# A change to a kernel

A Trainium2 kernel in Tile. Each change is traced through the code before it is run; then its result is given, and at the end why.

## The inputs

From the reference program:

~~~python
D_MODEL = 1024
BATCH = 1
SEQ = 1024
DEPTH = 1
GRID_W = 64
D_MIX = D_MODEL
D_CONV = D_MIX // 2
D_ATTN = D_MIX - D_CONV
HEAD_DIM = 64
N_HEADS = D_ATTN // HEAD_DIM
CONV_WIDTH = 31
NA_ROWS = 8
NA_COLS = 16
D_FF = -(-8 * D_MODEL // (3 * 256)) * 256
D_IN = 2 * D_CONV + 3 * D_ATTN
EPS = 1e-6
kernel_name = "hybrid_conformer_conv_neighbourhood_attn_block"
_drawn_inputs = setup_inputs
def setup_inputs(seed: int = 0) -> dict:
    key = jax.random.key(seed)
    ks = jax.random.split(key, 16)
    f32 = jnp.float32
    n = lambda k, shape, s: (jax.random.normal(k, shape, f32) * s).astype(f32)
    return {
        "x": n(ks[0], (BATCH, SEQ, D_MODEL), 1.0),
        "norm1_g": 1.0 + n(ks[1], (DEPTH, D_MODEL), 0.02),
        "w_in": n(ks[2], (DEPTH, D_MODEL, D_IN), D_MODEL ** -0.5),
        "q_norm_g": 1.0 + n(ks[3], (DEPTH, HEAD_DIM), 0.02),
        "k_norm_g": 1.0 + n(ks[4], (DEPTH, HEAD_DIM), 0.02),
        "rpb": n(ks[5], (DEPTH, N_HEADS, 2 * NA_ROWS - 1, 2 * NA_COLS - 1), 0.1),
        "dw_kernel": n(ks[6], (DEPTH, CONV_WIDTH, D_CONV), CONV_WIDTH ** -0.5),
        "dw_bias": n(ks[7], (DEPTH, D_CONV), 0.02),
        "conv_ln_g": 1.0 + n(ks[8], (DEPTH, D_CONV), 0.02),
        "conv_ln_b": n(ks[9], (DEPTH, D_CONV), 0.02),
        "w_out": n(ks[10], (DEPTH, D_MIX, D_MODEL), D_MIX ** -0.5),
        "norm2_g": 1.0 + n(ks[11], (DEPTH, D_MODEL), 0.02),
        "w_gate": n(ks[12], (DEPTH, D_MODEL, D_FF), D_MODEL ** -0.5),
        "w_up": n(ks[13], (DEPTH, D_MODEL, D_FF), D_MODEL ** -0.5),
        "w_down": n(ks[14], (DEPTH, D_FF, D_MODEL), D_FF ** -0.5),
    }
def setup_inputs(seed=0):
    import zlib
    import numpy as np
    out = dict(_drawn_inputs(seed))
    spreads = {}
    factors = {'norm1_g': 5.151,
     'q_norm_g': 8.0,
     'k_norm_g': 8.0,
     'rpb': 5.783,
     'dw_bias': 11.391,
     'conv_ln_g': 19.796,
     'conv_ln_b': 19.197,
     'norm2_g': 4.093}
    for name, (base, spread) in spreads.items():
        noise = np.random.default_rng([zlib.crc32(name.encode()), seed]).standard_normal(out[name].shape)
        drawn = base * np.exp(spread * noise) if base else spread * noise
        out[name] = __import__('jax').numpy.asarray(drawn.astype(out[name].dtype))
    for name, factor in factors.items():
        out[name] = (out[name] * factor).astype(out[name].dtype)
    return out
~~~

## The kernel

This version passes the check below. Parts that the changes do not touch are left out, as marked.

~~~python
import numpy as np
import concourse.bass as bass
import concourse.tile as tile
from concourse import bacc, bass_utils, mybir
F32 = mybir.dt.float32
F32R = mybir.dt.float32r
I32 = mybir.dt.int32
AF = mybir.ActivationFunctionType
OP = mybir.AluOpType
PSUM = bass.MemoryType.PSUM
P = 128
D = 1024
S = 1024
KB = D // P
DC = 512
NH = 8
HD = 64
CW = 31
FF = 2816
FB = FF // P
EPS = 1e-6
NEG = -1e30
GW = 64
AR = 12
SIDE = ((16, 17, 18, 19, 20, 21, 22),) * 2 + ((16, 17, 18, 19, 20, 21, 22, 23, 24),) + (tuple(range(16, 28)),)
WIN = ((0, 24, 8), (8, 32, 0), (24, 32, 0), (40, 24, 0))
def layout(v):
# ... lines 28 to 38 left out
    par = np.concatenate([
# ... lines 40 to 43 left out
        f["conv_ln_b"].reshape(4, P).T,
        np.concatenate([f["q_norm_g"]] * 2)[:, None],
        np.concatenate([f["k_norm_g"]] * 2)[:, None],
    ], axis=1)
    out = {
        "x": f["x"],
        "x2": f["x"].reshape(2, 8, 4, 16, 2, 4, P).transpose(0, 5, 6, 4, 2, 1, 3).reshape(2, 4, P, 1024),
        "xt": f["x"].T.reshape(4, 2, P, 2, 512).transpose(3, 0, 2, 1, 4),
        "ag": ag.reshape(8, P, KB * P),
# ... lines 53 to 62 left out
def body(tc, a):
    from contextlib import ExitStack
    with ExitStack() as ctx:
        build(ctx, tc, a)
def build(ctx, tc, a):
    nc = tc.nc
    pe, act, dve, pool = nc.tensor, nc.scalar, nc.vector, nc.gpsimd
    sb = ctx.enter_context(tc.tile_pool(name="sb", bufs=1))
    ps = ctx.enter_context(tc.tile_pool(name="ps", bufs=1, space=PSUM))
    ctx.enter_context(tc.manual_schedule())
    dr = ctx.enter_context(tc.tile_pool(name="dr", bufs=1, space=bass.MemoryType.DRAM))
    def T(tag, shape, bufs, name, dt=F32):
        return sb.tile(shape, dt, tag=tag, bufs=bufs, name=name)
    def G(name, dt=F32):
        return T("G", [P, 1024], 22, name, dt)
    def R(name):
        return T("R", [P, 1024], 3, name)
    def H(name, dt=F32):
        return T("H", [P, 4096], 6, name, dt)
    def ST(name, dt=F32):
        return T("st", [P, 512], 5, name, dt)
    def SM(name, n=8):
        return T("sm", [P, 8], 16, name)[:, :n]
    def lr(w):
        return w[:, :512], w[:, 512:]
    def mm(name):
        return ps.tile([P, 512], F32, tag="mm", bufs=4, name=name)
    def tp(name):
        return ps.tile([P, 512], F32, tag="tp", bufs=2, name=name)
    def cv(name):
        return ps.tile([P, 1024], F32, tag="cv", bufs=1, name=name)
    def split(hi, lo, src, sub=(pool,)):
        act.copy(hi, src)
        n = src.shape[-1] // len(sub)
        for i, eng in enumerate(sub):
            sl = slice(i * n, (i + 1) * n)
            eng.tensor_tensor(*[w[..., sl] for w in (lo, src, hi.bitcast(F32))], OP.subtract)
    def mac(acc, l, r, start, stop):
        (lh, ll), (rh, rl) = l, r
        pe.matmul(acc, lh, rh, start=start, stop=False, skip_group_check=True)
        pe.matmul(acc, lh, rl, start=False, stop=False, skip_group_check=True)
        pe.matmul(acc, ll, rh, start=False, stop=stop, skip_group_check=True)
    woven = []
    def weave():
        if woven:
            woven.pop(0)()
    def unravel():
        while woven:
            weave()
    chunks, raws = [], {}
    pos = [0, 0]
    pending = []
    def want(src, name, dst, sub=(pool,), more=None):
        chunks.append((src, name, dst, sub, more))
    def add():
        if pending:
            pool.dma_start(*pending.pop(0), accum_op=OP.add)
    def issue():
        if pos[0] < len(chunks):
            src, name, _, _, more = chunks[pos[0]]
            raws[pos[0]] = R(name + "r")
            d = raws[pos[0]]
            if len(src.shape) == 3:
                d = d.rearrange("p (k m) -> p k m", k=src.shape[1])
            nc.sync.dma_start(d, src)
            if more is not None:
                pending.append((d, more))
            pos[0] += 1
    def take(n=1, ahead=True):
        for _ in range(n):
            i = pos[1]
            while pos[0] <= i:
                issue()
            _, _, dst, sub, _ = chunks[i]
            hi, lo = dst()
            split(hi, lo, raws.pop(i), sub)
            pos[1] += 1
            if ahead and pos[0] < i + 4:
                issue()
    def take_parts(jobs, n=4, sub=pool):
        i = pos[1]
        hi, lo = chunks[i][2]()
        w = 1024 // n
        def part(o):
            sl = slice(o, o + w)
            split(hi[:, sl], lo[:, sl], raws[i][:, sl], (sub,))
            if o + w == 1024:
                raws.pop(i)
                issue()
        pos[1] += 1
        jobs.extend(lambda o=o: part(o) for o in range(0, 1024, w))
    def g_pair(name, into):
        def dst():
            hl = (G(name + "h", F32R), G(name + "l", F32R))
            into.append(hl)
            return hl
        return dst
# ... lines 160 to 169 left out
    BLK = {"B11": 0, "B12": 1, "B21": 2, "B22": 3}
    SUM = {"P3": ("B12", "B22"), "P4": ("P2", "B21")}
    pw = {(w, n): dr.tile([P, 2048], F32, name=w + n) for w in ("w4", "g4") for n in ("P1", "P2")}
    wq = {}
    def block(w, n):
        return pw[w, n] if n in ("P1", "P2") else a[w][BLK[n]]
    def sum_step(w, n, m):
        if m in ("B12", "P1"):
            nc.scalar.dma_start(pw[w, n], block(w, m))
        else:
            pool.dma_start(pw[w, n], block(w, m), accum_op=OP.add, max_dma_last_dim=2048)
    at_step = {n + k: (w, *args) for k, w in enumerate(("w4", "g4"))
               for n, args in ((5, ("P1", "B12")), (8, ("P1", "B11")), (24, ("P2", "P1")), (32, ("P2", "B22")))}
    def wq_dst(n, j):
        def dst():
            if j == 0:
                wq[n] = H(f"w{n}", F32R)
            return [wq[n][:, o + j * 1024:o + j * 1024 + 1024] for o in (0, 2048)]
        return dst
    for n in ("B11", "P3", "P4", "P2", "P1", "B21", "B22"):
        for j in range(2):
            src, *more = [block("w4", m)[64 * j:64 * j + 64].rearrange("r (h e) -> (r h) e", h=2) for m in SUM.get(n, (n,))]
            want(src, f"{n}{j}", wq_dst(n, j), more=more[0] if more else None)
    hT = [[H(f"hT{h}{w}", F32R).rearrange("p (k s) -> p k s", s=512) for w in range(2)] for h in range(2)]
    x_t, xr = {}, {}
    FIRST, SECOND, ALL = slice(0, 256), slice(256, 512), slice(0, 512)
    def load_x(t):
        x_t[t] = G(f"x{t}")
        nc.sync.dma_start(x_t[t], a["x"][t * P:(t + 1) * P, :])
    def load_xt(h, kp, sl):
        if (h, kp) not in xr:
            xr[h, kp] = G(f"xt{h}{kp}").rearrange("p (k s) -> p k s", s=512)
        nc.sync.dma_start(xr[h, kp][:, :, sl], a["xt"][h, kp][:, :, sl])
    for kp in range(4):
        load_xt(0, kp, FIRST)
        if kp < 3:
            issue()
    ones = ST("ones")[:, :P]
    ident = T("ident", [P, P], 1, "ident")
    par = T("par", [P, 146], 1, "par")
# ... lines 210 to 213 left out
    qg, kg = par[:, 144:145], par[:, 145:146]
    eps = T("eps", [P, 1], 1, "eps")
    dve.memset(eps, EPS)
    warm = SM("warm", 1)
    act.activation(warm, eps, AF.Sqrt)
    pool.memset(ones, 1.0)
    pool.affine_select(ident, ones, pattern=[[-1, P]], compare_op=OP.is_equal, fill=0.0,
                       base=0, channel_multiplier=1)
    qgs = T("qgs", [P, 1], 1, "qgs")
    dve.tensor_scalar(qgs, qg, HD ** -0.5, None, op0=OP.mult)
    t1 = [dr.tile([NH, 16, 15, ncol], F32, name=f"t1{ty}") for ty, ncol in enumerate((24, 32, 24))]
    tf = {(rh, ty): dr.tile([8, 16, NH, AR * t1[ty].shape[-1]], F32, name=f"tf{rh}{ty}")
          for rh in range(2) for ty in range(3)}
    def rstd_of(ss, scale, name):
        n = ss.shape[-1]
        sd = SM(name + "d", n)
        act.activation(sd, ss, AF.Sqrt, bias=eps, scale=scale)
        r = SM(name + "r", n)
        dve.reciprocal(r, sd)
        return r
    r1 = T("r1", [P, 8], 1, "r1")
    def h_split(h, k, sl):
        src = xr[h, k // 2][:, k % 2, sl]
        hi, lo = [w[:, k, sl] for w in hT[h]]
        act.activation(hi, src, AF.Copy, scale=g1[:, k:k + 1])
        dve.scalar_tensor_tensor(lo, src, g1[:, k:k + 1], hi.bitcast(F32), OP.mult, OP.subtract)
    def bn_sum(t, ss=None):
        st, mv = T("bn", [P, 2, 6], 2, f"sb{t}"), SM(f"sv{t}", 2)
        ss = SM(f"s1{t}", 1) if ss is None else ss
        for i in range(2):
            dve.bn_stats(st[:, i], x_t[t][:, i * 512:(i + 1) * 512])
        dve.bn_aggr(mv, st)
        dve.scalar_tensor_tensor(ss, mv[:, 0:1], mv[:, 0:1], mv[:, 1:2], OP.mult, OP.add)
        return ss, 1.0
    def sq_sum(t):
        ss = SM(f"s1{t}", 1)
        act.activation(cv(f"j{t}"), x_t[t], AF.Square, accum_out=ss)
        return ss, 1.0 / D
    def stats1(t):
        ss, scale = (bn_sum if t % 2 else sq_sum)(t)
        sd = SM(f"sd1{t}", 1)
        act.activation(sd, ss, AF.Sqrt, bias=eps, scale=scale)
        dve.reciprocal(r1[:, t:t + 1], sd)
    rb = []
    def r_rows(h):
        if not rb:
            rb.append(G("rb"))
        pt = tp(f"rb{h}")
        for i in range(4):
            pe.transpose(pt[:, i * P:(i + 1) * P], r1[:, 4 * h + i:4 * h + i + 1].to_broadcast([P, P]), ident)
        dve.tensor_copy(rb[0][:, h * 512:(h + 1) * 512], pt)
    def nat(n, t):
        z = mm(f"z{n}{t}")
        h, o = divmod(t * P, 512)
        for k in range(KB):
            mac(z, [q[:, k, o:o + P] for q in hT[h]],
                [q[:, (k % 2) * 512:(k % 2) * 512 + 512] for q in wn[n][k // 2]], k == 0, k == KB - 1)
            weave()
        return z
    u = []
    def span(t):
        lo, hi = max(0, 15 - t), min(S, S + 15 - t)
        return slice(lo, hi), slice(lo + t - 15, hi + t - 15)
    def conv_taps():
        for c in range(4):
# ... lines 279 to 281 left out
            acc = cv(f"cv{c}")
            dve.tensor_scalar(acc, uc, dwk[:, c, 15:16], dwb[:, c:c + 1], op0=OP.mult, op1=OP.add)
            yield True
            for t in range(CW):
                if t != 15 and t not in SIDE[c]:
                    o, i = span(t)
                    dve.scalar_tensor_tensor(acc[:, o], uc[:, i], dwk[:, c, t:t + 1], acc[:, o], OP.mult, OP.add)
                    yield True
            for _ in range(2 * len(SIDE[c])):
# ... lines 291 to 295 left out
    def side_taps():
        for c in range(4):
# ... lines 298 to 302 left out
            for n, t in enumerate(SIDE[c]):
                o, i = span(t)
                if n == 0:
                    pool.memset(pa[:, S - 1:], 0.0)
                    act.activation(pa[:, o], uc[:, i], AF.Copy, scale=dwk[:, c, t:t + 1])
                else:
                    pr = G(f"pr{c}{t}")
                    act.activation(pr[:, o], uc[:, i], AF.Copy, scale=dwk[:, c, t:t + 1])
                    pool.tensor_tensor(pa[:, o], pa[:, o], pr[:, o], OP.add)
                aside[c][1] = n == len(SIDE[c]) - 1
                yield
    sides = side_taps()
    def side():
        next(sides, None)
    conv = conv_taps()
    def pump(n):
        for _ in range(n):
            if not next(conv, False):
                return
    qT, kT = H("qT").rearrange("p (c s) -> p c s", s=S), H("kT").rearrange("p (c s) -> p c s", s=S)
    def head_sq(n, t, z):
        sq, ss = ST(f"sq{n}{t}"), SM(f"s{n}{t}")
        r = r1[:, t:t + 1]
        if n == 0 or t < 4:
            act.activation(sq, z, AF.Square, scale=r)
            if n == 0:
                pump(1)
            dve.tensor_reduce(ss, sq.rearrange("p (h d) -> p h d", d=HD), mybir.AxisListType.X, OP.add)
        else:
            for h in range(NH):
                act.activation(sq[:, h * HD:(h + 1) * HD], z[:, h * HD:(h + 1) * HD], AF.Square, scale=r,
                               accum_out=ss[:, h:h + 1])
        sd = SM(f"d{n}{t}")
        act.activation(sd, ss, AF.Sqrt, bias=eps, scale=1.0 / HD)
        return sd
    def head_scale(n, t, z, sd):
        r = SM(f"r{n}{t}")
        dve.reciprocal(r, sd)
        dve.tensor_scalar(r, r, r1[:, t:t + 1], None, op0=OP.mult)
        zn = ST(f"zn{n}{t}")
        dve.tensor_tensor(zn.rearrange("p (h d) -> p h d", d=HD), z.rearrange("p (h d) -> p h d", d=HD),
                          r[:, :, None].to_broadcast([P, NH, HD]), OP.mult)
        return zn
    def head_T(n, t, zn):
        pt = tp(f"zt{n}{t}")
        for c in range(4):
            pe.transpose(pt[:, c * P:(c + 1) * P], zn[:, c * P:(c + 1) * P], ident)
        if n == 0:
            q5 = qT.rearrange("p c (h b i j) -> p c h b i j", h=2, b=4, j=16)
            p5 = pt.rearrange("p (c i b j) -> p c i b j", c=4, i=2, j=16)
            for i in range(2):
                act.activation(q5[:, :, t // 4, :, 2 * (t % 4) + i, :], p5[:, :, i], AF.Copy, scale=qgs)
        else:
            act.activation(kT[:, :, t * P:(t + 1) * P], pt.rearrange("p (c s) -> p c s", s=P), AF.Copy, scale=kg)
    vd = dr.tile([S, 512], F32, name="vd")
    def value_out(t, z):
        vs = ST(f"vs{t}")
        act.activation(vs, z, AF.Copy, scale=r1[:, t:t + 1])
        nc.scalar.dma_start(vd[t * P:(t + 1) * P, :], vs)
    pend = []
    n_steps = [0]
    def step(post=None, n_taps=4):
        n_steps[0] += 1
        if n_steps[0] in at_step:
            sum_step(*at_step[n_steps[0]])
        todo = pend[:]
        pend.clear()
        if post is not None:
            pend.append(post)
        behind()
# ... lines 373 to 377 left out
    def head_post(n, t, z):
        def f(n_taps):
            sd = head_sq(n, t, z)
            pump(1 if n == 0 else 2)
            zn = head_scale(n, t, z, sd)
            pump(1)
            woven.extend([lambda: None] * 7)
            woven.append(lambda: head_T(n, t, zn))
            if n == 0:
                side()
        return f
    def glu_step(c, h, part, accs, extra=None):
        acc = accs[part] = mm(f"gl{c}{h}{part}")
        w = [q.rearrange("p (k m) -> p k m", m=P) for q in wag[1 - part, c][0]]
# ... lines 392 to 396 left out
        def gate(n_taps):
            sg = accs["sg"] = ST(f"sg{c}{h}")
            row = rb[0][:, h * 512:(h + 1) * 512]
            dve.tensor_tensor(sg, acc, row, OP.mult)
            act.activation(sg, sg, AF.Sigmoid)
            dve.tensor_tensor(sg, sg, row, OP.mult)
            pump(n_taps - 1)
        def val(n_taps):
            if h == 0:
                u.append([G(f"u{c}"), False])
            dve.tensor_tensor(u[c][0][:, h * 512:(h + 1) * 512], acc, accs["sg"], OP.mult)
            u[c][1] = h == 1
            pump(3)
# ... lines 410 to 414 left out
        def fill1(ty):
            n = 15 * t1[ty].shape[-1]
            nc.sync.dma_start(t1[ty].rearrange("h j u b -> (h j) (u b)"), neg[:, :n])
        def fill2(rh, ty):
            n = 3 * AR * t1[ty].shape[-1] if ty != 1 else 2 * AR * 32
            for o in range(0, NH * AR * t1[ty].shape[-1], n):
                w = min(n, NH * AR * t1[ty].shape[-1] - o)
                nc.sync.dma_start(tf[rh, ty].rearrange("i j h c -> (i j) (h c)")[:, o:o + w], neg[:, :w])
        def run(ty, j):
            b0, shift = ((max(j - 8, 0), 15), (j, 7), (min(j, 8), 7))[ty]
            o = b0 - j + shift
            nc.sync.dma_start(t1[ty][:, j, :, b0:b0 + 16], a["rpb"][:, :, o:o + 16])
        def rows_of(rh, ty, i):
            ncol = t1[ty].shape[-1]
            a0 = max(i - 4, 0) if rh == 0 else min(i, 4)
            u0 = a0 - i + (7 if rh == 0 else 3)
            nc.sync.dma_start(tf[rh, ty][i, :, :, a0 * ncol:(a0 + 8) * ncol],
                              t1[ty][:, :, u0:u0 + 8, :].rearrange("h j u b -> j h (u b)"))
# ... lines 433 to 441 left out
    def behind(n=6):
        for _ in range(n):
            if aside_dma:
                aside_dma.pop(0)()
    def project(n, t, post):
        z = nat(n, t)
        step(post(n, t, z))
# ... lines 449 to 475 left out
    stats1(3)
    take(1, False)
    for q in range(4):
        load_xt(1, q, ALL)
    project(1, 3, head_post)
    for t in range(4, 8):
        load_x(t)
    take(1)
    r_rows(0)
    for k in range(4):
# ... lines 486 to 488 left out
    for k in range(4, KB):
        h_split(1, k, ALL)
    ss = SM("s14", 4)
    for t in range(4, 8):
        bn_sum(t, ss[:, t - 4:t - 3])
    act.activation(ss, ss, AF.Sqrt, bias=eps)
    dve.reciprocal(r1[:, 4:], ss)
    glu_step(0, 0, 1, accs)
    bias_tables()
# ... lines 498 to 500 left out
    for t in range(4, 8):
        project(1, t, head_post)
        if t in (4, 6):
            take()
    for c in range(1, 4):
        for h in range(2):
            accs = {}
            for part in range(2):
                glu_step(c, h, part, accs)
                if c < 3 and part == 0 or c == 3 and (h, part) != (1, 1):
                    take(2 if c == 3 and h == part == 0 else 1)
    for t in range(8):
        project(0, t, head_post)
        if t % 2 == 0:
            take()
    def table(rh, ty):
        n = AR * t1[ty].shape[-1]
        src = tf[rh, ty].rearrange("i j h c -> (i j) (h c)")
        if rh == 0 and ty == 0:
            parts = [(G(f"tab{k}")[:, :n * min(3, NH - 3 * k)], 3 * k) for k in range(3)]
        else:
            parts = [(H(f"tab{rh}{ty}")[:, :NH * n], 0)]
        heads = []
        for w, h0 in parts:
            nc.sync.dma_start(w, src[:, h0 * n:h0 * n + w.shape[-1]])
            heads += [w[:, o:o + n] for o in range(0, w.shape[-1], n)]
        return heads
    vwt, vw = {}, {}
    def load_vw(cb, g):
        c0, ncol, _ = WIN[cb]
        if g % 2 == 0:
            vwt[cb, g // 2] = G(f"vw{cb}{g}").rearrange("p (g d) -> p g d", d=512)
        vw[cb, g] = vwt[cb, g // 2][:4 * ncol, g % 2, :]
        nc.sync.dma_start(vw[cb, g], vd.rearrange("(r c) d -> r c d", c=GW)[g * 4:g * 4 + 4, c0:c0 + ncol, :])
    k4 = kT.rearrange("p c (r w) -> p c r w", w=GW)
    order = [(rh, cb) for cb in (0, 3, 1, 2) for rh in range(2)]
    tab, es, pTs, os_, at, sums, pp = {}, {}, {}, {}, {}, {}, {}
    def score_mm(i):
        s_, hp = divmod(i, 4)
        rh, cb = order[s_]
        t = rh * 4 + cb
        c0, ncol, _ = WIN[cb]
        out = []
        for hh in range(2):
            s = mm(f"s{i}{hh}")[:, :AR * ncol]
            pe.matmul(s, qT[hh * HD:(hh + 1) * HD, hp, t * P:(t + 1) * P],
                      k4[hh * HD:(hh + 1) * HD, hp, rh * 4:rh * 4 + AR, c0:c0 + ncol], start=True, stop=True)
            out.append(s)
        return out
    def score_exp(i, ss):
        s_, hp = divmod(i, 4)
        rh, cb = order[s_]
        n = AR * WIN[cb][1]
        e = es[i] = G(f"e{i}").rearrange("p (h n) -> p h n", h=2)[:, :, :n]
        rs = SM(f"rs{i}", 2)
        for hh in range(2):
            mx = SM(f"mx{i}{hh}", 1)
            dve.tensor_tensor_reduce(out=e[:, hh], in0=ss[hh], in1=tab[rh, cb][2 * hp + hh], scale=-1.0,
                                     scalar=3.0e38, op0=OP.add, op1=OP.min, accum_out=mx)
            act.activation(e[:, hh], e[:, hh], AF.Exp, bias=mx, scale=-1.0, accum_out=rs[:, hh:hh + 1])
        sums[i] = rs
    def score_norm(i):
        rs = sums.pop(i)
        dve.reciprocal(rs, rs)
        for hh in range(2):
            pool.tensor_scalar(es[i][:, hh], es[i][:, hh], rs[:, hh:hh + 1], 1.0, op0=OP.mult, op1=OP.mult)
    def flip(i):
        s_, hp = divmod(i, 4)
        m = 4 * WIN[order[s_][1]][1]
        pp[i] = cv(f"p{i}")
        for hh in range(2):
            pt = pp[i][:, hh * 512:hh * 512 + 384]
            for g in range(3):
                pe.transpose(pt[:m, g * P:(g + 1) * P], es[i][:, hh, g * m:(g + 1) * m], ident)
        pTs[i] = G(f"pT{i}").rearrange("p (n h q) -> p n h q", h=2, q=P)[:m, :3]
    def flip_out(i, hh):
        m = pTs[i].shape[0]
        (dve.tensor_copy, act.copy)[hh](pTs[i][:, :, hh], pp[i][:m, hh * 512:hh * 512 + 384].rearrange(
            "p (n q) -> p n q", q=P))
    def weigh(i):
        s_, hp = divmod(i, 4)
        rh, cb = order[s_]
        if hp == 0:
            os_[s_] = tp(f"o{s_}").rearrange("p (c q) -> p c q", c=4)
        for g in range(3):
            for hh in range(2):
                c = (2 * hp + hh) * HD
                pe.matmul(os_[s_][hh * HD:(hh + 1) * HD, hp], vw[cb, rh + g][:, c:c + HD], pTs[i][:, g, hh],
                          start=g == 0, stop=g == 2)
    rowf, diff, a11 = [], [], {}
    def evac_hi(s_):
# ... lines 592 to 594 left out
        if s_ == 1:
            early.append(ST("early").rearrange("p (c q) -> p c q", c=4))
            act.copy(early[0], os_[s_])
            return
# ... lines 599 to 604 left out
    def early_split(j):
        hi, lo = [a11[w, j][:, :, 0] for w in range(2)]
        split(hi, lo, early[0][:, 2 * j:2 * j + 2], (dve,))
    def evac_lo(s_, js=(0, 1)):
        rh, cb = order[s_]
        if rh == 0:
            return
        if not diff:
            diff.extend(G(f"df{j}").rearrange("p (c b q) -> p c b q", c=2, b=4) for j in range(2))
        for j in js if s_ > 1 else ():
            dve.tensor_tensor(a11[1, j][:, :, cb], os_[s_][:, 2 * j:2 * j + 2], a11[0, j][:, :, cb].bitcast(F32), OP.subtract)
        for j in js:
            dve.tensor_tensor(diff[j][:, :, cb], os_[s_][:, 2 * j:2 * j + 2], rowf[j][:, :, cb], OP.subtract)
    def value(t):
        z = nat(2, t)
        step(lambda n_taps: (value_out(t, z), pump(n_taps)))
    jobs = []
    def load_window(cb):
        for g in range(4):
            load_vw(cb, g)
# ... lines 625 to 633 left out
    pump(200)
    act.activation(warm, eps, AF.Exp)
    s0 = score_mm(0)
    value(6)
    for g in range(3):
        load_vw(0, g)
    score_exp(0, s0)
    s1 = score_mm(1)
    value(7)
    score_norm(0)
    score_exp(1, s1)
    step()
    load_vw(0, 3)
    load_window(3)
    tab[1, 3] = table(1, 2)
    xd = dr.tile([S, D], F32, name="xd")
    x2, sqs, qop = {}, {}, {}
    def right(p, c):
        if p == "n1":
            return [a11[w, c // 2][:, c % 2].rearrange("p b q -> p (b q)") for w in range(2)]
        return [qop[LHS[p]][:, o + c * 512:o + c * 512 + 512] for o in (0, 2048)]
    LHS = {"n7": "Q3", "n4": "A22", "n6": "Q2", "n5": "Q1", "n2": "A12", "n3": "Q4"}
    RHS = {"n1": "B11", "n7": "P3", "n4": "P4", "n6": "P2", "n5": "P1", "n2": "B21", "n3": "B22"}
    JB, EARLY, LATE, FULL = range(4), (slice(0, 256), slice(384, 512)), (slice(256, 384),), (slice(0, 512),)
    def proj(p, jb, acc, cs=range(4), start=True, parts=FULL, woven=True):
        w = wq[RHS[p]]
        for c in cs:
            for sl in parts:
                mac(acc[:, sl], [w[:, o + c * 512 + jb * P:o + c * 512 + jb * P + P] for o in (0, 2048)],
                    [q[:, sl] for q in right(p, c)], start and c == 0 and sl.start == 0, c == 3)
            if woven:
                weave()
    def q_split(n, f, j, eng):
        if j == 0:
            qop[n] = H(n, F32R)
        split(*[qop[n][:, o + j * 1024:o + j * 1024 + 1024] for o in (0, 2048)],
              f[j].rearrange("p c b q -> p (c b q)"), (eng,))
    wide = [None] * 3
    def four(name):
        n = len(wide)
        wide.append(lr(cv(name)) if n % 4 == 0 else wide[n - 2] if n % 4 == 2 else None)
        return tp(name) if n % 2 else wide[n][n % 4 // 2]
    def conv_T(t):
        y = mm(f"y{t}")
        for c in range(4):
            pe.transpose(y[:, c * P:(c + 1) * P], u[c][0][:, t * P:(t + 1) * P], ident)
        return y
    mvs = par[:, 8:24].rearrange("p (t n) -> p t n", n=2)
    rc = par[:, 24:32]
    def conv_norm(t):
        y = conv_T(t)
        st6 = SM(f"bs{t}", 6)
        dve.bn_stats(st6, y)
        dve.bn_aggr(mvs[:, t], st6)
        if t % 2 == 0:
            xh.extend(lr(G(f"xh{t}")))
        act.copy(xh[t], y)
    def rsqrt(out, v, name):
        n = v.shape[-1]
        w, g, q = SM(name + "w", n), SM(name + "g", n), SM(name + "q", n)
        dve.tensor_scalar(w, v, EPS, None, op0=OP.add)
        dve.tensor_scalar(g.bitcast(I32), w.bitcast(I32), 1, None, op0=OP.logical_shift_right)
        dve.tensor_scalar(g.bitcast(I32), g.bitcast(I32), -1.0, float(0x5F3759DF), op0=OP.mult, op1=OP.add)
        yield
        for i in range(3):
            dve.tensor_tensor(q, g, g, OP.mult)
            dve.scalar_tensor_tensor(q, q, 0.25 ** i, w, OP.mult, OP.mult)
            dve.scalar_tensor_tensor(g, q, -3.0, g, OP.add, OP.mult)
            yield
        dve.tensor_scalar(out, g, -0.125, None, op0=OP.mult)
        yield
    def conv_scale(t, eng):
        eng.tensor_scalar(xh[t], xh[t], mvs[:, t, 0:1], rc[:, t:t + 1], op0=OP.subtract, op1=OP.mult)
    def conv_silu(h, c):
        y = four(f"z{h}{c}")
        for i in range(4):
            pe.transpose(y[:, i * P:(i + 1) * P], xh[4 * h + i][:, c * P:(c + 1) * P], ident)
        act.activation(y, y, AF.Silu, bias=lnb[:, c:c + 1], scale=lng[:, c:c + 1])
        n = ("A22", "A12")[h]
        if c == 0:
            qop[n] = H(n, F32R)
        tiles = lambda w: w.rearrange("p (b i j) -> p i b j", b=4, j=16)
# ... lines 716 to 723 left out
    def conv_diff(h, c, y4):
        tiles = lambda w: w.rearrange("p (b i j) -> p i b j", b=4, j=16)
        d, r = [tiles(w[c // 2][:, c % 2].rearrange("p b q -> p (b q)")) for w in (diff, rowf)]
        dve.tensor_tensor(d, y4, d, OP.subtract if h else OP.add)
        if h == 0:
            dve.tensor_tensor(r, r, y4, OP.subtract)
    def xrow(t):
        return a["x2"][t // 4, t % 4]
    def load_x2(t):
        x2[t] = G(f"x2{t}")
        nc.sync.dma_start(x2[t], xrow(t))
    def add_x(t):
        return lambda: pool.dma_start(x2[t], xrow(t), accum_op=OP.add)
    def put(t, d, acc, op=OP.add, eng=dve):
        w = x2[t][:, d * 512:(d + 1) * 512]
        eng.tensor_tensor(w, w, acc, op)
    xh, pb = [], {}
    def fill(*cs):
        if 0 not in pb:
            pb[0] = mm("n10")
        proj("n1", 0, pb[0], cs, parts=EARLY, woven=False)
    def read(p, jb):
        acc = pb[jb]
        if p == "n1":
            x2[4 + jb] = G(f"x2{4 + jb}")
            l, r = lr(x2[4 + jb])
            act.copy(l, acc)
            dve.tensor_scalar(r, acc, -1.0, None, op0=OP.mult)
        elif p == "n7":
            put(jb, 1, acc, OP.subtract)
            put(jb, 0, acc)
        elif p in ("n4", "n6"):
            put(jb, 0, acc, OP.add if p == "n4" else OP.subtract)
        elif p == "n5":
            put(jb, 1, acc)
            put(4 + jb, 1, acc)
            squares(jb)
        elif p == "n2":
            put(4 + jb, 0, acc)
        else:
            put(4 + jb, 1, acc)
            squares(4 + jb)
    while pos[0] < pos[1] + 3:
        issue()
    for i in range(2, 32 + 2):
        if i == 5:
            tab[0, 1] = tab[0, 2] = table(0, 1)
        if i == 9:
            tab[1, 1] = tab[1, 2] = table(1, 1)
        if i in (6, 18):
            load_window(1 + i // 18)
        if i in (17, 21, 25, 29):
            take_parts(jobs)
        if i in (15, 25, 30):
            add()
        if i < 32:
            ss = score_mm(i)
        if i >= 32:
            fill(*((0, 1) if i == 32 else (2,)))
        if i < 33:
            score_norm(i - 1)
        flip(i - 2)
        flip_out(i - 2, 1)
        if i < 32:
            score_exp(i, ss)
        flip_out(i - 2, 0)
        if i % 2 and i < 19:
            conv_norm(i // 2 - 1)
        if i == 18:
            root = rsqrt(rc, mvs[:, :, 1], "rc")
        if 18 <= i < 23:
            next(root)
        if 23 <= i < 31:
            conv_scale(i - 23, dve)
        if i == 33:
            act.activation(warm, eps, AF.Silu)
            conv_silu(0, 0)
        if i > 2:
            weigh(i - 3)
            if i % 4 == 2:
                evac_hi(i // 4 - 1)
            elif i > 6 and i % 4 in (0, 3):
                evac_lo((i + 1) // 4 - 2, (0,) if i % 4 == 3 else (1,))
        if i in (20, 22):
            early_split(i // 2 - 10)
        if jobs:
            jobs.pop(0)()
    fill(3)
    rt = {}
    g2, one = par[:, 32:40], par[:, 40:41]
    nc.sync.dma_start(g2, a["g2"])
    dve.memset(one, 1.0)
    rw = G("rw")
    def squares(t):
        nc.sync.dma_start(xd[t * P:(t + 1) * P, :], x2[t])
        h, jb = divmod(t, 4)
        if jb == 0:
            sqs[h] = G(f"sq{h}")
            act.activation(sqs[h], x2[t], AF.Square)
            return
        sq = cv(f"sq{t}")
        act.activation(sq, x2[t], AF.Square)
        if sqs.get((h, "last")):
            sqs.pop((h, "last"))()
        sqs[h, "last"] = lambda: dve.tensor_tensor(sqs[h], sqs[h], sq, OP.add)
    def token_sums(h):
        pt = tp(f"ss{h}")
        for k in range(4):
            for d in range(2):
                o = d * 512 + k * P
                pe.matmul(pt[:, k:k + 1], sqs[h][:, o:o + P], one, start=d == 0, stop=d == 1)
        v, rt[h] = SM(f"v2{h}", 4), SM(f"r2{h}", 4)
        dve.tensor_scalar(v, pt[:, :4], 1.0 / D, None, op0=OP.mult)
        for _ in rsqrt(rt[h], v, f"q2{h}"):
            pass
    def token_rows(h):
        pt = tp(f"rw{h}")
        for k in range(4):
            pe.transpose(pt[:, k * P:(k + 1) * P], rt[h][:, k:k + 1].to_broadcast([P, P]), ident)
        act.copy(lr(rw)[h], pt)
    def split2(hi, lo, src, jb, d, eng=dve):
        g = g2[:, 4 * d + jb:4 * d + jb + 1]
        act.activation(hi, src, AF.Copy, scale=g)
        eng.scalar_tensor_tensor(lo, src, g, hi.bitcast(F32), OP.mult, OP.subtract)
    HK, QF = KB // 2, FB // 2
    raws2, top, tsum = {}, {}, {}
    ms = [m + h * QF for m in range(QF) for h in range(2)]
    SRC = {"m6": "P2", "m5": "P1", "m7": "P3", "m3": "B22", "m4": "P4"}
    firsts = [(i, None) for i in range(4)] + [(p, pr) for pr in range(2) for p in SRC]
    queue = firsts + [(i, j) for i in range(4, FB) for j in range(2)]
    n_prep, later = [0, 0], {}
    def next_raw():
        if queue:
            n, j = key = queue.pop(0)
            raws2[key] = R(f"gu{n}{j}")
            if n in SRC:
                d = raws2[key].rearrange("p (i e) -> p i e", i=2)
                src, *more = [block("g4", m)[64 * j:64 * j + 64].rearrange("(i r) (h e) -> (r h) i e", i=2, h=4)
                              for m in SUM.get(SRC[n], (SRC[n],))]
                nc.sync.dma_start(d, src)
                if more:
                    later[n_prep[1] + 2] = (d, more[0])
            else:
                nc.sync.dma_start(raws2[key], a["gu"][ms[n], j or 0])
    def t_sums(i, ns):
        (b11, b21), (b12, b22) = lr(raws2[i, 0]), lr(raws2[i, 1])
        for n in ns:
            if n in (1, 3):
                tsum[i, n // 2] = G(f"ts{i}{n}")
            p1, p2 = lr(tsum[i, 0])
            o, l, r = ((p1, b11, b12), (p2, p1, b22), (None, b12, b22), (None, p2, b21))[n - 1]
            dve.tensor_tensor(lr(tsum[i, 1])[n - 3] if o is None else o, l, r, OP.add)
    ORDER = ("m1", "m6", "m2", "m5", "m7", "m3", "m4")
    products = [(i, p) for k in (0, 2) for p in ("m1", "m2") for i in (k, k + 1)]
    products += [(i, p) for k in (0, 2) for p in SRC for i in (k, k + 1)]
    products += [(i, p) for i in range(4, FB) for p in ORDER]
    tasks = list(products)
    def prep(n=1):
        for _ in range(n):
            if not tasks:
                return
            n_prep[1] += 1
            if n_prep[1] in later:
                pool.dma_start(*later.pop(n_prep[1]), accum_op=OP.add)
            i, p = tasks.pop(0)
            top[i, p] = lr(G(f"t{i}{p}", F32R))
            if i < 4:
                key = (i, None) if p in ("m1", "m2") else (p, i // 2)
                src = lr(raws2[key])[p == "m2" if p in ("m1", "m2") else i % 2]
                last = p == "m2" or p in SRC and i % 2
            else:
                if p in ("m1", "m6"):
                    t_sums(i, (1, 2) if p == "m1" else (3, 4))
                b = {"m1": (0, 0), "m2": (0, 1), "m3": (1, 1)}.get(p)
                n = {"m5": 0, "m6": 1, "m7": 2, "m4": 3}.get(p)
                src = lr(raws2[i, b[0]])[b[1]] if b else lr(tsum[i, n // 2])[n % 2]
                last = p in ("m2", "m3")
            split(*top[i, p], src, (pool,))
            if last:
                next_raw()
    h2 = []
    sn, sop = {}, {}
    y22 = {}
    def scaled22(jb):
        if jb % 2 == 0:
            y22[jb], y22[jb + 1] = lr(G(f"y{jb}"))
        act.activation(y22[jb], lr(x2[4 + jb])[1], AF.Copy, scale=g2[:, 4 + jb:5 + jb])
    def s_sum(jb, ns):
        (x11, x12), (x21, _) = lr(x2[jb]), lr(x2[jb + 4])
        ga, gb = [g2[:, 4 * d + jb:4 * d + jb + 1] for d in range(2)]
        for n in ns:
            if n == 1:
                sn[jb] = G(f"sn{jb}")
            s1, s2 = lr(sn[jb])
            if n == 3:
                dve.tensor_tensor(x21, x11, x21, OP.subtract)
            else:
                o, l, g, r = {1: (s1, x21, ga, y22[jb]), 2: (s2, x11, ga, s1), 4: (x12, x12, gb, s2)}[n]
                dve.scalar_tensor_tensor(o, l, g, r, OP.mult, OP.subtract)
    def s_split(n, jb, eng=dve):
        if n not in sop:
            if n == "S4":
                q = [lr(G(f"S4{i}", F32R)) for i in range(HK)]
                sop[n] = [[w[h] for w in q] for h in range(2)]
            else:
                q = H(n, F32R).rearrange("p (w k s) -> p w k s", w=2, s=512)
                sop[n] = [[q[:, h, i] for i in range(HK)] for h in range(2)]
        hi, lo = sop[n][0][jb], sop[n][1][jb]
        if n == "S3":
            split2(hi, lo, lr(x2[jb + 4])[0], jb, 0, eng)
        else:
            src = {"S1": lambda: sn[jb][:, :512], "S2": lambda: sn[jb][:, 512:],
                   "A22": lambda: y22[jb], "S4": lambda: lr(x2[jb])[1]}[n]()
            split(hi, lo, src, (eng,))
    def left2(jb, d):
        if not h2:
            h2.extend(H(f"h2{w}", F32R).rearrange("p (k s) -> p k s", s=512) for w in range(2))
        split2(*[q[:, 4 * d + jb] for q in h2], lr(x2[jb])[d], jb, d)
    skip = lambda: None
    cs = {}
    def weaves(n, **at):
        row = [[] for _ in range(n)]
        for k, fs in at.items():
            row[int(k[1:])].extend(fs if isinstance(fs, (list, tuple)) else [fs])
        woven.extend(lambda fs=fs: [f() for f in fs] for fs in row)
    def QS(n, f, j, eng):
        return lambda: q_split(n, f, j, eng)
    def C(h, c):
        return lambda: conv_silu(h, c)
    def A(jb, d):
        return lambda: left2(jb, d)
    def TS(h):
        return lambda: token_sums(h)
    def Y(jb):
        return lambda: scaled22(jb)
    def TR(h):
        return lambda: token_rows(h)
    def SS(t, *ns):
        return lambda: s_sum(t, ns)
    def SP(n, t, eng=dve):
        return lambda: s_split(n, t, eng)
    def group(p):
        for jb in JB:
            more = p in ("n7", "n5")
            if not more:
                pb[jb] = mm(f"{p}{jb}")
            proj(p, jb, pb[jb], start=not more)
            read(p, jb)
    for jb in JB:
        load_x2(jb)
    weaves(12, s0=lambda: (weigh(31), evac_hi(7), evac_lo(7)), s1=QS("Q3", diff, 0, pool), s2=lambda: tails.pop()(), s3=add,
           s4=QS("Q3", diff, 1, pool), s6=C(0, 1), s10=take)
    pb[1] = mm("n11")
    proj("n1", 1, pb[1], parts=EARLY)
    for jb in range(2):
        proj("n1", jb, pb[jb], parts=LATE, woven=False)
        read("n1", jb)
    for jb in (2, 3):
        pb[jb] = mm(f"n1{jb}")
        proj("n1", jb, pb[jb])
        read("n1", jb)
    weaves(16, s1=C(0, 2), s5=take, s9=C(0, 3), s11=add_x(4), s13=QS("Q2", diff, 0, pool))
    group("n7")
    weaves(16, s0=C(1, 0), s1=add_x(7), s2=QS("Q2", diff, 1, pool), s4=take, s6=C(1, 1), s8=add_x(5), s9=take, s12=QS("Q1", rowf, 0, pool))
    group("n4")
    weaves(16, s0=C(1, 2), s1=add_x(6), s2=take, s5=C(1, 3), s7=QS("Q1", rowf, 1, pool), s10=take, s13=QS("Q4", diff, 0, pool))
    group("n6")
    weaves(16, s1=take, s3=QS("Q4", diff, 1, pool), s6=take)
    group("n5")
    while pos[0] < len(chunks):
        issue()
    for _ in range(3):
        next_raw()
    weaves(16, s0=take, s2=A(0, 0), s4=A(1, 0), s6=A(2, 0), s8=A(3, 0), s1=lambda: sqs.pop((0, "last"))(), s9=[TS(0), prep], s10=take, s11=A(0, 1), s13=[TR(0), prep])
    group("n2")
    weaves(16, s1=A(1, 1), s3=prep, s4=A(2, 1), s7=[A(3, 1), prep])
    group("n3")
    sop["A11"], sop["A12"] = ([[w[:, o + k] for k in range(HK)] for w in h2] for o in (0, HK))
    sqs_last = lambda: sqs.pop((1, "last"))()
    plan = {
        0: dict(s1=[Y(0), Y(1)], s2=sqs_last, s3=SS(0, 1, 2)),
        1: dict(s0=Y(2), s1=Y(3), s2=SS(1, 1, 2)),
        2: dict(s1=SS(2, 1, 2)),
        3: dict(s1=SS(3, 1, 2), s3=SP("S2", 0)),
        4: dict(s1=SP("S2", 1), s3=SP("S2", 2)),
        5: dict(s0=TS(1), s1=SP("S2", 3), s2=SS(0, 4), s3=SP("S1", 0)),
        6: dict(s1=SP("S1", 1), s2=[TR(1), SS(1, 4)], s3=SP("S1", 2)),
        7: dict(s0=SP("S1", 3), s1=SS(2, 4), s2=SS(3, 4), s3=SS(0, 3)),
        8: dict(s1=SS(1, 3), s2=SS(2, 3), s3=SS(3, 3)),
        9: dict(s1=SP("S3", 0), s3=SP("S3", 1)),
        10: dict(s1=SP("S3", 2), s3=SP("S3", 3)),
        12: dict(s1=SP("S4", 0), s3=SP("S4", 1)),
        13: dict(s1=SP("S4", 2), s3=SP("S4", 3)),
        14: dict(s1=SP("A22", 0), s3=SP("A22", 1)),
        15: dict(s1=SP("A22", 2), s3=SP("A22", 3)),
    }
    assert not pending
    sd = dr.tile([QF, P, 7 * 512], F32, name="sd")
    LEFT = {"m1": "A11", "m2": "A12", "m3": "S4", "m4": "A22", "m5": "S1", "m6": "S2", "m7": "S3"}
    gt, bank, sl, u2, late = {}, {}, {}, {}, []
    def product(i, p):
        w = {"m1": "A", "m2": "A", "m7": "D", "m4": "D"}.get(p, "B")
        if p in ("m1", "m6", "m7"):
            bank[i, w] = (tp if w == "D" else mm)(f"{w}{i}")
        acc, (th, tl), s = bank[i, w], top.pop((i, p)), sop[LEFT[p]]
        for k in range(HK):
            mac(acc, [q[:, k * P:(k + 1) * P] for q in (th, tl)], [s[h][k] for h in range(2)],
                k == 0 and p in ("m1", "m6", "m7"), k == HK - 1)
            weave()
        return acc
    def evac(i, p, acc):
        if p == "m1":
            gt[i] = G(f"g{i}")
        l, r = lr(gt[i])
        if p == "m1":
            act.copy(l, acc)
        elif p == "m6":
            u2[i] = ST(f"u2{i}")
            dve.tensor_tensor(u2[i], acc, l, OP.subtract)
        elif p == "m2":
            if i < 4 and i % 2 == 0:
                sl[i], sl[i + 1] = lr(G(f"sl{i}"))
            elif i > 3:
                sl[i] = acc
            dve.tensor_tensor(acc, acc, lr(rw)[0], OP.mult)
            act.activation(sl[i], acc, AF.Silu)
            scaled.append(lambda: dve.tensor_tensor(sl[i], sl[i], lr(rw)[0], OP.mult))
        elif p == "m5":
            dve.tensor_tensor(r, acc, l, OP.subtract)
            if scaled:
                scaled.pop(0)()
        elif p == "m7":
            dve.tensor_tensor(r, r, acc, OP.subtract)
        elif p == "m3":
            dve.tensor_tensor(l, acc, l, OP.subtract)
            while scaled:
                scaled.pop(0)()
            dve.tensor_tensor(l, sl[i], l, OP.mult)
            keep(i, 0, l)
        else:
            dve.tensor_tensor(acc, acc, u2[i], OP.subtract)
            dve.tensor_tensor(acc, acc, lr(rw)[1], OP.mult)
            act.activation(acc, acc, AF.Silu)
            def f():
                dve.tensor_tensor(r, lr(rw)[1], r, OP.mult)
                dve.tensor_tensor(r, acc, r, OP.mult)
                keep(i, 1, r)
            late.append(f)
    kept, scaled = {}, []
    def keep(i, j, w):
        k, h = divmod(i, 2)
        kept[h, j] = w
        if (j, h) != (1, 0):
            c = {(0, 0): 4, (0, 1): 5, (1, 1): 6}[j, h]
            nc.sync.dma_start(sd[k][:, c * 512:(c + 1) * 512], w)
        seen.add((i, j))
        if all((2 * k + hh, jj) in seen for hh in range(2) for jj in range(2)):
            g11, g21, g12, g22 = kept[0, 0], kept[0, 1], kept[1, 0], kept[1, 1]
            q = [G(f"sd{k}{n}") for n in range(2)]
            (s1, s2), (s3, s4) = lr(q[0]), lr(q[1])
            def f(n):
                o, x, y, op = ((s1, g21, g22, OP.add), (s2, s1, g11, OP.subtract),
                               (s3, g11, g21, OP.subtract), (s4, g12, s2, OP.subtract))[n]
                dve.tensor_tensor(o, x, y, op)
                if n in (1, 3):
                    nc.sync.dma_start(sd[k][:, n // 2 * 1024:n // 2 * 1024 + 1024], q[n // 2])
            extra.extend(lambda n=n: f(n) for n in range(4))
    seen, extra = set(), []
    SEQ = ("m1", "m2", "m6", "m5", "m7", "m3", "m4")
    COL = {"m1": 4, "m2": 5, "m6": 1, "m5": 0, "m7": 2, "m3": 3, "m4": 6}
    items = [(p, k) for p in SEQ for k in range(QF)]
    wd, sraw, blk, t2, ops, om = {}, {}, {}, {}, {}, {}
    def load_wd(k, h):
        if k not in wd:
            wd[k] = G(f"wd{k}")
        nc.sync.dma_start(wd[k][:, h * 512:(h + 1) * 512], a["wd"][k, :, h * 512:(h + 1) * 512])
    def load_item(n):
# ... lines 1101 to 1103 left out
        if n % 2 == 0:
            sraw[n // 2] = R(f"sr{n}")
        w = lr(sraw[n // 2])[n % 2]
        nc.sync.dma_start(w, sd[k][:, COL[p] * 512:(COL[p] + 1) * 512])
        if p == "m1":
            load_wd(k, 0)
# ... lines 1110 to 1114 left out
    def t2_at(k):
        if 0 not in t2:
            t2[0] = H("t2")
        return (t2[0] if k < 8 else om["m1"])[:, k % 8 * 512:k % 8 * 512 + 512]
    def prep_item(n):
# ... lines 1120 to 1133 left out
        if p == "m4":
            dve.tensor_tensor(w2[:, :512], w2[:, :512], t2_at(k), OP.subtract)
        src = {"m1": lambda: w1[:, :512], "m2": lambda: w2[:, :512], "m3": lambda: w2[:, 512:],
               "m4": lambda: w2[:, :512], "m5": lambda: w1[:, :512], "m7": lambda: w1[:, 512:],
               "m6": lambda: t2_at(k)}[p]()
        split(q[:, 0], q[:, 1], lr(sraw[n // 2])[n % 2], (dve,))
        split(q[:, 2], q[:, 3], src, (dve,))
        ops[n] = q
    def prep_items(n):
        for _ in range(n):
            prep_item(n_prep[0])
            n_prep[0] += 1
    for n, (i, p) in enumerate(products):
        if n in plan:
            weaves(HK, **plan[n])
        acc = product(i, p)
        evac(i, p, acc)
        if late and p != "m4":
            late.pop(0)()
        if extra and p in ("m2", "m5", "m7", "m6"):
            extra.pop(0)()
        prep()
        if i == FB - 1 and p in ("m2",):
            for q in range(4):
# ... lines 1158 to 1160 left out
    while late:
        late.pop(0)()
    while extra:
        extra.pop(0)()
    GA = [mm(f"A{t}d") for t in range(4)]
    GB = [tp("B0d"), tp("B1d"), *lr(cv("B2d"))]
    res = {}
    def load_res(p, t):
        tok, d = {"m2": (0, 0), "m3": (0, 1), "m4": (1, 0), "m7": (1, 1)}[p]
        res[p, t] = ST(f"res{p}{t}")
        nc.sync.dma_start(res[p, t], xd[(4 * tok + t) * P:(4 * tok + t + 1) * P, d * 512:(d + 1) * 512])
    def store(p, t, w):
        tok, d = {"m2": (0, 0), "m3": (0, 1), "m4": (1, 0), "m7": (1, 1)}[p]
        (nc.scalar if p == "m4" else nc.sync).dma_start(a["out"][tok, t][:, d * 512:(d + 1) * 512], w)
    def quarter(w, o, t):
        return w[:, o + t * 512:o + t * 512 + 512]
# ... lines 1177 to 1195 left out
    def add_res(p, t):
        w = {"m7": quarter(om["u"], 2048, t), "m3": quarter(om["m1"], 2048, t), "m4": quarter(om["u"], 0, t)}[p]
        pool.tensor_tensor(w, w, res[p, t], OP.add)
    def down(n, t):
        p, k = items[n]
        acc, q = (GA if p in ("m1", "m2", "m7", "m4") else GB)[t], ops[n]
        mac(acc, [q[:, 2 + h, t * P:(t + 1) * P] for h in range(2)], [q[:, h] for h in range(2)],
            k == 0 and p in ("m1", "m6", "m7"), k == QF - 1)
# ... lines 1204 to 1226 left out
def kernel(**inputs):
# ... lines 1228 to 1230 left out
    for k, v in arrays.items():
        ins[f"in_{k}"] = v
        aps[k] = nc.dram_tensor(f"in_{k}", v.shape, mybir.dt.from_np(v.dtype), kind="ExternalInput").ap()
    aps["out"] = nc.dram_tensor("out_0_dram", (2, 4, P, 1024), F32, kind="ExternalOutput").ap()
# ... lines 1235 to 1240 left out
~~~

## The check

Each version is built for the chip and then run in the instruction-level simulator with its race detector on. The run must end, and the outputs must be finite and agree with the reference within bounds. A version can fail by a data race, a semaphore race, a deadlock, NaN or inf, wrong values, a read of memory that it has not written, or a refusal by the build. The simulator fills memory that was never written with NaN and refuses most reads of bytes that still belong to an earlier tile. Tile gives a tile its slot at its first write; tiles of one tag take their slots in the order in which the code first writes them, while other ready work may be reordered; a deadlock over slots is found when the kernel is built.

## Change 1, to the kernel above

~~~diff
--- before.py
+++ after.py
@@ -832,10 +832,16 @@
             for d in range(2):
                 o = d * 512 + k * P
                 pe.matmul(pt[:, k:k + 1], sqs[h][:, o:o + P], one, start=d == 0, stop=d == 1)
-        v, rt[h] = SM(f"v2{h}", 4), SM(f"r2{h}", 4)
-        dve.tensor_scalar(v, pt[:, :4], 1.0 / D, None, op0=OP.mult)
-        for _ in rsqrt(rt[h], v, f"q2{h}"):
-            pass
+        rt[h] = SM(f"r2{h}", 4)
+        if h:
+            v = SM("v2", 4)
+            dve.tensor_scalar(v, pt[:, :4], 1.0 / D, None, op0=OP.mult)
+            rt["steps"] = rsqrt(rt[h], v, "q2")
+        else:
+            sd = SM("d2", 4)
+            act.activation(sd, pt[:, :4], AF.Sqrt, bias=eps, scale=1.0 / D)
+            dve.reciprocal(rt[h], sd)
+            act.activation(warm, eps, AF.Silu)
     def token_rows(h):
         pt = tp(f"rw{h}")
         for k in range(4):
@@ -913,12 +919,11 @@
         ga, gb = [g2[:, 4 * d + jb:4 * d + jb + 1] for d in range(2)]
         for n in ns:
             if n == 1:
-                sn[jb] = G(f"sn{jb}")
-            s1, s2 = lr(sn[jb])
+                sn[jb] = ST(f"sn{jb}")
             if n == 3:
                 dve.tensor_tensor(x21, x11, x21, OP.subtract)
             else:
-                o, l, g, r = {1: (s1, x21, ga, y22[jb]), 2: (s2, x11, ga, s1), 4: (x12, x12, gb, s2)}[n]
+                o, l, g, r = {1: (sn[jb], x21, ga, y22[jb]), 2: (x11, x11, ga, sn[jb]), 4: (x12, x12, gb, x11)}[n]
                 dve.scalar_tensor_tensor(o, l, g, r, OP.mult, OP.subtract)
     def s_split(n, jb, eng=dve):
         if n not in sop:
@@ -932,7 +937,7 @@
         if n == "S3":
             split2(hi, lo, lr(x2[jb + 4])[0], jb, 0, eng)
         else:
-            src = {"S1": lambda: sn[jb][:, :512], "S2": lambda: sn[jb][:, 512:],
+            src = {"S1": lambda: sn[jb], "S2": lambda: lr(x2[jb])[0],
                    "A22": lambda: y22[jb], "S4": lambda: lr(x2[jb])[1]}[n]()
             split(hi, lo, src, (eng,))
     def left2(jb, d):
@@ -994,24 +999,26 @@
         issue()
     for _ in range(3):
         next_raw()
-    weaves(16, s0=take, s2=A(0, 0), s4=A(1, 0), s6=A(2, 0), s8=A(3, 0), s1=lambda: sqs.pop((0, "last"))(), s9=[TS(0), prep], s10=take, s11=A(0, 1), s13=[TR(0), prep])
+    weaves(16, s0=take, s2=A(0, 0), s4=A(1, 0), s6=A(2, 0), s8=A(3, 0), s1=lambda: sqs.pop((0, "last"))(), s9=[TS(0), prep], s10=take, s11=A(0, 1), s12=TR(0), s13=prep)
     group("n2")
     weaves(16, s1=A(1, 1), s3=prep, s4=A(2, 1), s7=[A(3, 1), prep])
     group("n3")
     sop["A11"], sop["A12"] = ([[w[:, o + k] for k in range(HK)] for w in h2] for o in (0, HK))
     sqs_last = lambda: sqs.pop((1, "last"))()
+    root2 = lambda: next(rt["steps"])
     plan = {
-        0: dict(s1=[Y(0), Y(1)], s2=sqs_last, s3=SS(0, 1, 2)),
-        1: dict(s0=Y(2), s1=Y(3), s2=SS(1, 1, 2)),
-        2: dict(s1=SS(2, 1, 2)),
-        3: dict(s1=SS(3, 1, 2), s3=SP("S2", 0)),
-        4: dict(s1=SP("S2", 1), s3=SP("S2", 2)),
-        5: dict(s0=TS(1), s1=SP("S2", 3), s2=SS(0, 4), s3=SP("S1", 0)),
-        6: dict(s1=SP("S1", 1), s2=[TR(1), SS(1, 4)], s3=SP("S1", 2)),
-        7: dict(s0=SP("S1", 3), s1=SS(2, 4), s2=SS(3, 4), s3=SS(0, 3)),
-        8: dict(s1=SS(1, 3), s2=SS(2, 3), s3=SS(3, 3)),
-        9: dict(s1=SP("S3", 0), s3=SP("S3", 1)),
-        10: dict(s1=SP("S3", 2), s3=SP("S3", 3)),
+        0: dict(s1=[Y(0), Y(1)], s2=sqs_last, s3=SS(0, 1, 3, 2)),
+        1: dict(s0=Y(2), s1=Y(3), s3=SS(1, 1, 3, 2)),
+        2: dict(s3=SS(2, 1, 3, 2)),
+        3: dict(s0=SP("S2", 0), s2=SS(3, 1, 3, 2), s3=SP("S2", 1)),
+        4: dict(s1=SP("S2", 2), s3=SP("S2", 3)),
+        5: dict(s0=TS(1), s1=SP("S1", 0), s2=root2, s3=root2),
+        6: dict(s1=SP("S1", 1), s2=root2, s3=root2),
+        7: dict(s0=[root2, SP("S1", 2)], s2=TR(1), s3=SP("S1", 3)),
+        8: dict(s1=SS(0, 4), s2=SS(1, 4)),
+        9: dict(s1=SS(2, 4), s2=SS(3, 4), s3=SP("S3", 0)),
+        10: dict(s1=SP("S3", 1), s3=SP("S3", 2)),
+        11: dict(s1=SP("S3", 3)),
         12: dict(s1=SP("S4", 0), s3=SP("S4", 1)),
         13: dict(s1=SP("S4", 2), s3=SP("S4", 3)),
         14: dict(s1=SP("A22", 0), s3=SP("A22", 1)),
~~~

### Trace

1. Hunks, in order.
   - `token_sums`: for h=0 the bit-trick `rsqrt` becomes an ACT `Sqrt` on PSUM plus a DVE reciprocal, then a `Silu` into `warm`. For h=1 the generator is stored in `rt["steps"]`. Tag sm.
   - `s_sum`: `sn[jb]` moves from tag G (1024 wide) to tag st (512 wide). S2 is written over `x11`, the left half of `x2[jb]`. S4 reads `x11`.
   - `s_split`: sources of S1 and S2 follow.
   - n2 weave: `TR(0)` moves to s12, `prep` stays at s13.
   - `root2` and `plan`: steps for products 0 to 11 are rearranged, with a new entry 11.

2. `token_sums(0)`. `act.activation(sd, pt[:, :4], AF.Sqrt, bias=eps, scale=1.0 / D)` computes sqrt(ss/D + eps), and `dve.reciprocal(rt[h], sd)` inverts it. The old path scaled by 1/D and added `EPS` inside `rsqrt`, so the value is the same. ScalarE may read PSUM, `sd` is SBUF, and `eps` is a [P,1] tile set at the start. The four columns of `pt` are closed groups, each column finished before the next, so a later start cannot spoil an earlier sum.
   The extra write to `warm` lengthens that sm tile's life. `warm` was already held through the attention loop up to i=33, while hundreds of sm tiles turned over. In this phase the live sm tiles are `sd`, `rt` and the `rsqrt` temporaries, well under 16.

3. `token_sums(1)` and the generator. `rsqrt` yields once after the shift and multiply, three times in the loop, and once after `out`: five yields. `root2` occurs at 5 s2, 5 s3, 6 s2, 6 s3 and 7 s0: five calls, so no StopIteration and the final write is issued. `rt["steps"]` is set at 5 s0, before the first call. `TR(1)` at 7 s2 reads `rt[1]` after the fifth call at 7 s0. Row half 1 of `rw` is first read in the m4 evacuation, and m4 of i=0 is product 16.

4. `TR(0)` at s12. `TS(0)` at s9 issues the Sqrt and reciprocal; `TR(0)` follows three weaves later. Can ACT waiting on PE here close a cycle? PE's `TS(0)` needs `sqs[0]`, finished by DVE from the s1 weave; the ACT squares behind it are in n5. `take` at s10 comes after the Sqrt on ACT, yet the pending `next_raw` loads need its R slot. Of 3 R slots at most two are held by the last two chunks, so raw 0 has a slot for the s9 `prep`; the PE work up to `TS(0)` waits on none of the later raws. No cycle.

5. Values in `s_sum`, new order `1, 3, 2`, for jb=0:
   - n=1: `sn = x21*ga - y22`, while x21 is still original.
   - n=3: `x21 = x11 - x21`, while x11 is still original.
   - n=2: `x11 = x11*ga - sn`, which is S2.
   - n=4, later: `x12 = x12*gb - x11`, which is S4 using S2.

   Had 2 come before 3, S3 would be wrong; the order given keeps it right. All four jb use the same tuple. The output of n=2 exactly coincides with its first input, a same-index overwrite in an elementwise op, and `sn` is separate.

6. Do other readers need the original x11 or x21? `left2(jb, 0)` and `left2(jb, 1)` run in groups n2 and n3, before product 0. `squares(t)` stores `x2[t]` to `xd` and squares it in n5 and n3, also earlier in the code. The store of `x2[4]` may still be in flight when n=3 writes x21 at product 0. The tiles are Tile-managed, so the write waits for that store. The store itself sits on the sync queue behind raw loads whose R slots are freed by earlier `take` and `prep` splits, so this wait points backwards only. `Y(jb)` reads only the right half of `x2[4+jb]`, which n=3 does not touch.

7. Readiness of the operands. Products 0 to 7 are m1/m2; m6 is at 8 and 9, m5 at 10 and 11, m7 at 12 and 13, m3 at 14 and 15, m4 at 16 and 17.
   - S2: splits at 3 s0, 3 s3, 4 s1, 4 s3; jb=3 is summed at 3 s2, before its split. Needed at 8.
   - S1: splits at 5 s1, 6 s1, 7 s0, 7 s3. Needed at 10.
   - S3: 9 s3, 10 s1, 10 s3, 11 s3. Needed at 12; each product weaves after its four k's, so s3 of 11 runs before product 12.
   - S4: n=4 at 8 and 9, splits at 12 and 13. Needed at 14.

   `SP("S2", ...)` reads `x11` before n=4, and n=4 only reads it.

8. Tag st, 5 slots. Could the four `sn` tiles starve `u2`? `sn` 0 to 3 are first written at products 0 to 3 and last read by S1 splits at 5, 6, 7, 7. `u2[0]` is written in evac of product 8 and `u2[1]` at 9, when all four are past. Earlier st users (`ones`, `sq`, `sg`, `zn`, `vs`, `early`) had finished by the end of attention. The holder of any left-out st tile cannot be seen, but even one leftover leaves four slots for four `sn`.

9. Tag G, 22 slots. Four `sn` tiles leave it. The longest extension is `x2[7]`, now read until 11 s3 instead of 10 s3. At products 8 to 11: x2 8, y 2, `rw` 1, `gt` 4, `sl` 2, tops 4, total 21. At 12, the right-token x2's are gone: 13 plus 4 tops plus 4 S4 tiles, 21. No slot wait turns forward. Tag H keeps its order h2, S2, S1, S3, A22: six tiles for six slots.

10. Tag tp, 2 slots: `ss1` at 5 is read by DVE at 5 s0, `rw1` at 7 is read by the ACT copy, and D banks start at 12. No overlap beyond two.

11. Weighing. Nothing found is a fault. The riskiest new access is the overwrite of `x11` by S2, closed by `SS(0, 1, 3, 2)` placing S3 first and by all `left2` and `squares` reads preceding product 0. The forecast is that the version passes.

Verdict before the run: it passes the check (chance of passing: 90 in 100).

### Result

The version passed the check.

## Why change 1 passed

A near version deadlocked:

~~~text
DeadlockException: Deadlock detected!
Tile gum30_4174 (needed by I-4175, InstDMACopy from kernel.py::869) is waiting for a slot of tag 'R' of pool 'sb' (bufs=3); all of that tag's slots are held by gum50_4083, gum60_3967, gum70_4107.
Tile t1m6_4171 (needed by I-4172, InstTensorCopy from kernel.py::95) is waiting for a slot of tag 'G' of pool 'sb' (bufs=22); all of that tag's slots are held by g0_4030, g1_4054, g2_4126, g3_4168, rw_3345, sl0_4077, sn0_4027, sn1_4048, sn2_4062, sn3_4071, t0m6_4128, t3m2_4104, x20_3346, x21_3348, x22_3350, x23_3352, x24_3409, x25_3424, x26_3452, x27_3473, y0_4017, y2_4039.
[cut]
~~~

From that version to this one:

~~~diff
--- before.py
+++ after.py
@@ -920,10 +920,9 @@
         for n in ns:
             if n == 1:
-                sn[jb] = G(f"sn{jb}")
-            s1, s2 = lr(sn[jb])
+                sn[jb] = ST(f"sn{jb}")
             if n == 3:
                 dve.tensor_tensor(x21, x11, x21, OP.subtract)
             else:
-                o, l, g, r = {1: (s1, x21, ga, y22[jb]), 2: (s2, x11, ga, s1), 4: (x12, x12, gb, s2)}[n]
+                o, l, g, r = {1: (sn[jb], x21, ga, y22[jb]), 2: (x11, x11, ga, sn[jb]), 4: (x12, x12, gb, x11)}[n]
                 dve.scalar_tensor_tensor(o, l, g, r, OP.mult, OP.subtract)
     def s_split(n, jb, eng=dve):
@@ -939,5 +938,5 @@
             split2(hi, lo, lr(x2[jb + 4])[0], jb, 0, eng)
         else:
-            src = {"S1": lambda: sn[jb][:, :512], "S2": lambda: sn[jb][:, 512:],
+            src = {"S1": lambda: sn[jb], "S2": lambda: lr(x2[jb])[0],
                    "A22": lambda: y22[jb], "S4": lambda: lr(x2[jb])[1]}[n]()
             split(hi, lo, src, (eng,))
@@ -1009,16 +1008,16 @@
     root2 = lambda: next(rt["steps"])
     plan = {
-        0: dict(s1=[Y(0), Y(1)], s2=sqs_last, s3=SS(0, 1, 2)),
-        1: dict(s0=Y(2), s1=Y(3), s2=SS(1, 1, 2)),
-        2: dict(s0=SS(2, 1, 2), s2=SS(3, 1, 2)),
-        3: dict(s1=SP("S2", 0), s3=SP("S2", 1)),
+        0: dict(s1=[Y(0), Y(1)], s2=sqs_last, s3=SS(0, 1, 3, 2)),
+        1: dict(s0=Y(2), s1=Y(3), s3=SS(1, 1, 3, 2)),
+        2: dict(s3=SS(2, 1, 3, 2)),
+        3: dict(s0=SP("S2", 0), s2=SS(3, 1, 3, 2), s3=SP("S2", 1)),
         4: dict(s1=SP("S2", 2), s3=SP("S2", 3)),
         5: dict(s0=TS(1), s1=SP("S1", 0), s2=root2, s3=root2),
         6: dict(s1=SP("S1", 1), s2=root2, s3=root2),
-        7: dict(s0=root2, s2=TR(1), s3=SP("S1", 2)),
-        8: dict(s1=SP("S1", 3), s2=SS(0, 4), s3=SS(1, 4)),
-        9: dict(s1=SS(2, 4), s2=SS(3, 4), s3=SS(0, 3)),
-        10: dict(s0=SS(1, 3), s1=SP("S3", 0), s2=SS(2, 3), s3=SP("S3", 1)),
-        11: dict(s0=SS(3, 3), s1=SP("S3", 2), s2=SP("S3", 3)),
+        7: dict(s0=[root2, SP("S1", 2)], s2=TR(1), s3=SP("S1", 3)),
+        8: dict(s1=SS(0, 4), s2=SS(1, 4)),
+        9: dict(s1=SS(2, 4), s2=SS(3, 4), s3=SP("S3", 0)),
+        10: dict(s1=SP("S3", 1), s3=SP("S3", 2)),
+        11: dict(s1=SP("S3", 3)),
         12: dict(s1=SP("S4", 0), s3=SP("S4", 1)),
         13: dict(s1=SP("S4", 2), s3=SP("S4", 3)),
~~~

The tightest resource is tag G, 22 slots. The message rules here: at first write, `t1m6` found all 22 held. Recounted from it: eight x2 tiles, `y0` and `y2`, `rw`, `g0` to `g3`, `sl0`, four `sn`, `t0m6` and `t3m2`.

That `prep` follows product 5. In the near version each `sn` held S1 and S2 together, and its `SS(0, 4)` to `SS(3, 4)`, at products 8 and 9, still read S2 there. The other long-lived tiles also end later: x2[4..7] with S3, x2[0..3] with S4, the y tiles with A22. The message names an `InstTensorCopy`, which fits `act.copy` in `split`. The kernel's `tc.manual_schedule()` makes ScalarE issue in the order written, so later S1 copies queue behind it. Likely `TR(1)` then waits too, through VectorE's `root2` steps behind the S1 subtraction, and keeps product 7 from releasing `t3m2`.

This version takes `sn` out of G with `sn[jb] = ST(f"sn{jb}")` and puts S2 in `x11`, a tile already live. The same point then holds 16 long-lived G tiles plus four tops: 20. The printed peak is 21, at products 6 to 9. The values stay right because `SS(0, 1, 3, 2)` takes S3 from the original `x11` before S2 replaces it.

On a chip. No chip run of this version is shown, and a pass in the simulator leaves that open.

The trace in hindsight. The forecast was right. Step 9 decided it, but its G totals of 21 are too high after product 9. Each S3 split from 9 s3 on ends one of `x2[4]` to `x2[7]`, so eight x2 tiles are not live through product 11, and only two of the four S4 tiles are first written at product 12. The step also leaves out products 6 and 7, where 21 is already reached. Its totals are upper bounds, so its conclusion stands. Step 8 closes the new st demand: four `sn` end with the S1 split at 7 s3, before `u2[0]` at product 8. Step 5 closes the in-place order.

Step 2 is false in "while hundreds of sm tiles turned over": the printed attention loop makes 101, namely 90 from `score_exp`, 8 from `conv_norm` and 3 from `rsqrt`. The conclusion does not depend on it.

Step 11 ranks the overwrite of `x11` as riskiest; the near run shows G occupancy was the narrower margin. The pass settles step 8's doubt about unseen st tiles for the build.

To carry over. When tiles that hold two values are kept until a later stage, count the whole tag at the `prep` calls before that stage, including tiles prepared ahead. When a value moves into a live tile, check that every reader of the old contents comes earlier.
